# A change to a kernel

A Trainium2 kernel in Tile for eight cores. Each change is traced through the code before it is run; then its result is given, and at the end why.

## The inputs

From the reference program:

~~~python
D_MODEL = 1024
BATCH = 1
SEQ = 1024
DEPTH = 1
CHUNK = 64
N_META = 16
BLOCK = math.gcd(N_META, CHUNK)
N_MIXERS = 2
N_LAYERS_A = (DEPTH + N_MIXERS - 1) // N_MIXERS
N_LAYERS_B = DEPTH // N_MIXERS
EPS = 1e-6
D_FF = 2816
A_HEADS = 8
A_DK = D_MODEL // 2 // A_HEADS
A_DV = D_MODEL // A_HEADS
A_CONV = 4
A_QK = A_HEADS * A_DK
A_V = A_HEADS * A_DV
A_COLS = 2 * A_QK + 2 * A_V + 2 * A_HEADS
B_HEADS = 8
B_DK = 128
B_DV = D_MODEL // B_HEADS
B_F = B_HEADS * B_DK
B_I = B_HEADS * B_DV
B_COLS = 2 * B_F + 2 * B_I
kernel_name = 'hybrid_mlstm_hgrn2_macaron_trunk'
_drawn_inputs = setup_float32
def setup_float32(seed: int = 0) -> dict:
    key = jax.random.key(0)
    ks = jax.random.split(key, 16)
    f32 = jnp.float32
    x = jax.random.normal(ks[0], (BATCH, SEQ, D_MODEL), f32)
    meta_tokens = jax.random.normal(ks[1], (N_META, D_MODEL), f32)
    norm_gains = 1.0 + 0.1 * jax.random.normal(ks[2], (DEPTH, 6, D_MODEL), f32)
    ffn_w_in = jax.random.normal(ks[3], (DEPTH, 2, D_MODEL, 2 * D_FF), f32) * D_MODEL ** -0.5
    ffn_w_out = jax.random.normal(ks[4], (DEPTH, 2, D_FF, D_MODEL), f32) * D_FF ** -0.5
    a_w_in = jax.random.normal(ks[5], (N_LAYERS_A, D_MODEL, A_COLS), f32) * D_MODEL ** -0.5
    a_conv_w = jax.random.normal(ks[6], (N_LAYERS_A, A_CONV, 2 * A_QK), f32) * A_CONV ** -0.5
    a_conv_b = 0.01 * jax.random.normal(ks[7], (N_LAYERS_A, 2 * A_QK), f32)
    i_bias = 0.1 * jax.random.normal(ks[8], (N_LAYERS_A, A_HEADS), f32)
    f_bias_a = jnp.linspace(3.0, 6.0, A_HEADS, dtype=f32)[None, :] + 0.1 * jax.random.normal(ks[9], (N_LAYERS_A, A_HEADS), f32)
    a_gate_b = jnp.concatenate([i_bias, f_bias_a], axis=-1)
    a_w_out = jax.random.normal(ks[10], (N_LAYERS_A, A_V, D_MODEL), f32) * A_V ** -0.5
    b_w_in = jax.random.normal(ks[11], (N_LAYERS_B, D_MODEL, B_COLS), f32) * D_MODEL ** -0.5
    b_f_bias = 0.1 * jax.random.normal(ks[12], (N_LAYERS_B, B_F), f32)
    b_lb_raw = 0.5 * jax.random.normal(ks[13], (DEPTH, B_F), f32)
    b_g_norm = 1.0 + 0.1 * jax.random.normal(ks[14], (N_LAYERS_B, B_I), f32)
    b_w_out = jax.random.normal(ks[15], (N_LAYERS_B, B_I, D_MODEL), f32) * B_I ** -0.5
    return {'x': x, 'meta_tokens': meta_tokens, 'norm_gains': norm_gains, 'ffn_w_in': ffn_w_in,
            'ffn_w_out': ffn_w_out, 'a_w_in': a_w_in, 'a_conv_w': a_conv_w, 'a_conv_b': a_conv_b,
            'a_gate_b': a_gate_b, 'a_w_out': a_w_out, 'b_w_in': b_w_in, 'b_f_bias': b_f_bias,
            'b_lb_raw': b_lb_raw, 'b_g_norm': b_g_norm, 'b_w_out': b_w_out}
def setup_float32(seed=0):
    import zlib
    import numpy as np
    out = dict(_drawn_inputs(seed))
    spreads = {}
    factors = {'a_conv_b': 3.946}
    for name, (base, spread) in spreads.items():
        noise = np.random.default_rng([zlib.crc32(name.encode()), seed]).standard_normal(out[name].shape)
        drawn = base * np.exp(spread * noise) if base else spread * noise
        out[name] = __import__('jax').numpy.asarray(drawn.astype(out[name].dtype))
    for name, factor in factors.items():
        out[name] = (out[name] * factor).astype(out[name].dtype)
    return out
def setup_inputs():
    return {k: jnp.asarray(v).astype(jnp.bfloat16) for k, v in setup_float32(0).items()}
~~~

## The kernel

This version passes the check below. Parts that the changes do not touch are left out, as marked.

~~~python
import contextlib
import math
from concourse import mybir
import concourse.bass as bass
from concourse.libnrt import ArmIdentity
from concourse.replica_groups import get_dma_mask_from_physical
BF = mybir.dt.bfloat16
F32 = mybir.dt.float32
AF = mybir.ActivationFunctionType
ALU = mybir.AluOpType
ET = mybir.EngineType
GROUPS = [list(range(8))]
D = 1024
EPS = 1e-6
KSCALE = 8.0
NEG = -1.0e30
def core_at(arm, logical):
    return next(a.pa for a in (ArmIdentity(k, n=512) for k in range(512))
                if a.logical == logical and a.node_id_4 == arm.node_id_4)
def target(arm):
    return core_at(arm, arm.logical - arm.logical % 8)
def input_shard_spec():
    return {}
def bc(ap, axis, n):
    v = ap.unsqueeze(axis)
    shape = list(v.shape)
    shape[axis] = n
    return v.to_broadcast(shape)
def kernel(tc, ins, outs):
# ... lines 30 to 33 left out
    MT = [128, 128, 96]
    stack = contextlib.ExitStack()
    with stack:
        wp = stack.enter_context(tc.sbuf_pool(name="wp", bufs=1))
        cp = stack.enter_context(tc.sbuf_pool(name="cp", bufs=1))
        actp = stack.enter_context(tc.sbuf_pool(name="actp", bufs=1))
        work = stack.enter_context(tc.sbuf_pool(name="work", bufs=2))
        pp = stack.enter_context(tc.psum_pool(name="pp", bufs=8))
        def bank(name):
            return pp.tile([128, 512], F32, name=name, tag="bank")
        pid = nc.sync.partition_id()
        manual = contextlib.ExitStack()
        manual.enter_context(tc.manual_schedule(engines={ET.PE, ET.Activation, ET.DVE, ET.Pool}))
        ident = cp.tile([128, 128], BF, name="ident")
        identf = cp.tile([128, 128], F32, name="identf")
        ones_d = cp.tile([128, 128], BF, name="ones_d")
        ones_2d = cp.tile([128, 128], BF, name="ones_2d")
        onesf = cp.tile([128, 128], F32, name="onesf")
        eps = cp.tile([128, 1], F32, name="eps")
        mhalf = cp.tile([128, 1], F32, name="mhalf")
        tiny = cp.tile([128, 1], F32, name="tiny")
        logk = cp.tile([128, 1], F32, name="logk")
# ... lines 56 to 66 left out
        NR = [8, 8, 6]
        recv = [actp.tile([128, NR[m], 130], BF, name=f"recv{m}") for m in range(3)]
        zr = actp.tile([8, 2, 130], F32, name="zr")
        zq = actp.tile([128, 8, 130], BF, name="zq")
        vr = actp.tile([128, 8, 130], BF, name="vr")
        yr = actp.tile([128, 8, 128], BF, name="yr")
        GN = 98
        sstack = stack.enter_context(contextlib.ExitStack())
        sp_ = sstack.enter_context(tc.sbuf_pool(name="startup", bufs=1))
        ug = sp_.tile([128, 8, GN], BF, name="ug")
        gat = [sp_.tile([128, 8, 4 * GN], BF, name=f"gat{i}") for i in range(2)]
        stack_cc = stack.enter_context(contextlib.ExitStack())
        cc = stack_cc.enter_context(tc.collective(
            replica_groups=GROUPS, shared_outs=[b[:] for b in (*recv, zr, zq, vr, yr, *gat)], sems=9))
        def exchange(i, dst, src, pattern="R p S f -> S p R f", repeat=None):
            how = {"repeat": repeat} if repeat else {"rearrange": pattern}
            inc = cc.remote_dma_broadcast_einops(dst, src, remote_sem=cc.sems[i], **how)
            cc.wait_inc(cc.sems[i], inc, acquire=[dst])
        def warm(n):
            w = bank("warm")
            for _ in range(n):
                nc.tensor.matmul(w[:, 0:128], lhsT=ones_d[:], rhs=ones_d[:], start=True, stop=True, skip_group_check=True)
        warm(20)
        win0 = sp_.tile([128, 8, 2, 352], BF, name="win0")
        def xtile(name, n=128):
            return sp_.tile([128, 1024], BF, name=name, tag="xt", bufs=5)
        xt = [xtile("x0"), xtile("x1")]
        BN = [256, 4 * GN, 4 * GN]
        u1T = sp_.tile([128, 8, 256], BF, name="u1T")
# ... lines 96 to 98 left out
        graw = sp_.tile([48, 128], BF, name="graw")
        for t in range(2):
            nc.sync.dma_start(out=xt[t][:], in_=x[128 * t:128 * t + 128, :])
        nc.scalar.dma_start(out=graw[:], in_=ins["norm_gains"][0].rearrange("i (k p) -> (i k) p", p=128))
        nc.sync.dma_start(out=xg[0:96], in_=x.rearrange("(o r) d -> o r d", r=128)[2:8, bass.ds(pid * 16, 16)])
        nc.sync.dma_start(out=xg[96:98], in_=meta[bass.ds(pid * 2, 2), :])
        wsrc = ins["ffn_w_in"][0, 0].rearrange("(k p) (h f) -> p k h f", p=128, h=2)
        for k in range(4):
            for h in range(2):
                nc.sync.dma_start(out=win0[:, 2 * k:2 * k + 2, h],
                                  in_=wsrc[:, 2 * k:2 * k + 2, h, bass.ds(pid * 352, 352)])
        nc.sync.dma_start(out=xo[:], in_=x[bass.ds(pid * 128, 128), :])
        cw = cp.tile([5, 128], BF, name="cw")
        gb = cp.tile([8, 2], BF, name="gb")
        small = [(xom[0:2], meta[bass.ds(pid * 2, 2), :])]
        for g in range(2):
            small.append((gb[:, g:g + 1], ins["a_gate_b"][0, bass.ds(pid + 8 * g, 1)].partition_broadcast(8)))
        for half in range(2):
            sl = bass.ds(pid * 64 + 512 * half, 64)
            small.append((cw[0:4, 64 * half:64 * half + 64], ins["a_conv_w"][0, :, sl]))
            small.append((cw[4:5, 64 * half:64 * half + 64], ins["a_conv_b"][0:1, sl]))
        wgr = cp.tile([128, 8, 16], BF, name="wgr")
        aw = ins["a_w_in"][0].rearrange("(k p) f -> p k f", p=128)
        nc.sync.dma_start(out=wgr[:], in_=aw[:, :, 3072:3088])
        NW = 23
        last, gate = [], []
        def wload(dst, src):
            i = nc.sync.dma_start(out=dst, in_=src)
            last.append(i)
            if gate:
                tc.add_manual_dep(
                    i.ins, gate.pop().ins.name,
                    mybir.DependencyInfo(mybir.DependencyClass.Sync, mybir.DependencyReason.DATA), reason="gate")
            depth = 4 if 40 < len(last) < 73 else 5
            if len(last) > depth:
                tc.add_manual_dep(
                    i.ins, last[-1 - depth].ins.name,
                    mybir.DependencyInfo(mybir.DependencyClass.Sync, mybir.DependencyReason.DATA), reason="depth")
        def unit(name):
            return wp.tile([128, 2048], BF, name=name, tag="W", bufs=NW)
        wout1 = [[None] * 4 for _ in range(3)]
        src1 = ins["ffn_w_out"][0, 0].rearrange("(r f) d -> f r d", r=8)
        src1b = ins["ffn_w_out"][0, 0].rearrange("(r f) d -> r f d", r=8)
        for m in range(3):
            for q in range(NR[m] // 2):
                w = unit(f"wo1_{m}_{q}")[:].rearrange("p (r d) -> p r d", r=2)
                wout1[m][q] = w
                for r in range(2):
                    if m < 2:
                        wload(w[:, r], src1[128 * m:128 * m + 128, 2 * q + r])
                    else:
                        f0 = 256 + 16 * (2 * q + r)
                        wload(w[:, r], src1b[:, f0:f0 + 16])
                    if small:
                        nc.sync.dma_start(out=small[0][0], in_=small[0][1])
                        small.pop(0)
        ain = []
        for c in range(12):
            w = unit(f"ain{c}")[:].rearrange("p (k f) -> p k f", k=8)
            ain.append(w)
            for hf in range(2):
                wload(w[:, 4 * hf:4 * hf + 4], aw[:, 4 * hf:4 * hf + 4, 256 * c:256 * c + 256])
        g5 = cp.tile([128, 1024], BF, name="g5")
        nc.sync.dma_start(out=g5[:], in_=ins["norm_gains"][0, 5].partition_broadcast(128))
        aout = []
        aov = ins["a_w_out"][0].rearrange("(k p) d -> p k d", p=128)
        for q in range(4):
            w = unit(f"aout{q}")[:].rearrange("p (k d) -> p k d", k=2)
            aout.append(w)
            for j in range(2):
                wload(w[:, j], aov[:, 2 * q + j])
        win2, wout2 = {}, []
        src2 = ins["ffn_w_in"][0, 1].rearrange("(k p) (h f) -> p k h f", p=128, h=2)
        src3 = ins["ffn_w_out"][0, 1].rearrange("(f p) d -> p f d", p=128)
        def load_win2(p, qs=range(2)):
            for q in qs:
                w = unit(f"wi2_{p}_{q}")[:].rearrange("p (k h f) -> p k h f", k=4, h=2)
                win2.setdefault(p, []).append(w)
                for h in range(2):
                    wload(w[:, :, h], src2[:, 4 * q:4 * q + 4, h, 256 * p:256 * p + 256])
        def load_wout2(p):
            w = unit(f"wo2_{p}")[:].rearrange("p (f d) -> p f d", f=2)
            wout2.append(w)
            for j in range(2):
                wload(w[:, j], src3[:, 2 * p + j])
        units2 = []
        for p in range(13):
            if p < 11:
                units2 += [lambda p=p, q=q: load_win2(p, (q,)) for q in range(2)]
            if p >= 2:
                units2.append(lambda p=p: load_wout2(p - 2))
        for u in units2[:8]:
            u()
        gT = cp.tile([128, 6, 8], F32, name="gT")
        g1h = cp.tile([128, 8], F32, name="g1h")
# ... lines 194 to 196 left out
        def gains():
            nc.vector.tensor_copy(gT[:].rearrange("p a b -> p (a b)"), gpsb[:, 0:48])
            nc.vector.tensor_scalar(g1h[:], gT[:, 1], 0.5, None, ALU.mult)
            nc.vector.tensor_scalar(gT[:, 0], gT[:, 0], math.sqrt(D), None, ALU.mult)
        def norm_a(src, n, split=0):
            ss = work.tile([128, 2], F32, name="ss", bufs=9)
            rs = work.tile([128, 1], F32, name="rs", bufs=9)
            if split:
                sq = work.tile([128, 1024], BF, name="sq", bufs=1)
                nc.scalar.activation(sq[:n, 0:split], src[:, 0:split], AF.Square, accum_out=ss[:n, 0:1])
            if split < 1024:
                sqd = work.tile([128, 1024], BF, name="sqd", tag="xs", bufs=3)
                nc.vector.scalar_tensor_tensor(sqd[:n, split:1024], src[:, split:1024], 1.0, src[:, split:1024],
                                               ALU.mult, ALU.mult, accum_out=ss[:n, 1:2])
            if 0 < split < 1024:
# ... lines 212 to 218 left out
        def scale(t, src, n):
            xs[t] = work.tile([128, 1024], BF, name="xs", tag="xs", bufs=3)
            nc.vector.tensor_scalar(xs[t][:n], src, rs[t][:n], None, ALU.mult)
        def trans(t, n):
            tp = bank("tp")
            tps[t] = tp[:].bitcast(BF).rearrange("p (k t) -> p k t", k=8)
            for k in range(8):
                nc.tensor.transpose(tps[t][:, k, 0:n], xs[t][:n, 128 * k:128 * k + 128], ident[:n, :n])
        def evac(t, k0=0, k1=8):
            nc.vector.tensor_copy(u1T[:, k0:k1, 128 * t:128 * t + 128], tps[t][:, k0:k1])
        def fold(k):
            nc.vector.tensor_scalar(win0[:, k], win0[:, k], gT[:, 0, k:k + 1], None, ALU.mult)
        acts = [actp.tile([128, 8, 130], BF, name=f"act{m}", tag=f"act{m}") for m in range(3)]
        def piece_mm(m, b, pg, pu, k):
            M = MT[m]
            rhs = u1T[:, k] if b == 0 else gat[k // 4][:, 4 * b - 4:4 * b, GN * (k % 4):GN * (k % 4) + GN]
            for h, ps in ((0, pg), (1, pu)):
                nc.tensor.matmul(ps[:M, 0:BN[b]], lhsT=win0[:, k, h, 128 * m:128 * m + M], rhs=rhs,
                                 start=(k == 0), stop=(k == 7))
        def piece_ev(m, b, pg, pu):
            M = MT[m]
            sg = work.tile([128, 512], BF, name="sg", bufs=3)
# ... lines 241 to 255 left out
        def b0_mm(k):
            for m in range(3):
                piece_mm(m, 0, *b0[m], k)
# ... lines 259 to 295 left out
        xoT = cp.tile([128, 8, 130], BF, name="xoT")
# ... lines 297 to 306 left out
        def prep_res(n):
            rg = work.tile([128, 8, 130], BF, name="rg", tag="rg", bufs=1)
            rsq = work.tile([128, 8, 130], BF, name="rsq", tag="rsq", bufs=1)
            return rg, rsq
        def res_sum(rsq, n):
            sp = bank("sa")
            for d in range(8):
                nc.tensor.matmul(sp[:, 0:n], lhsT=ones_d[:], rhs=rsq[:, d, 0:n], start=(d == 0), stop=(d == 7))
            A = work.tile([128, 130], F32, name="A", tag="A", bufs=2)
            return A, lambda: nc.vector.tensor_scalar(A[:, 0:n], sp[:, 0:n], EPS, None, ALU.add)
        YG = [(0, 2), (2, 4), (4, 6), (6, 7), (7, 8)]
        DY = [(j, d - a) for j, (a, b) in enumerate(YG) for d in range(a, b)]
        def post_norm(mm, ybanks, gy, gu, res, rg, A, n, name):
            ysq = work.tile([128, 8, 130], BF, name="ysq", bufs=1)
            yg = work.tile([128, 8, 130], BF, name="yg", bufs=1)
            yx = work.tile([128, 8, 130], BF, name="yx", bufs=1)
            ygq = work.tile([128, 8, 130], BF, name="ygq", bufs=1)
            ygg = work.tile([128, 8, 130], BF, name="ygg", bufs=1)
            sp = bank("sums")
            sq = bank("sumq")
            def sumq(j):
                for d in range(*YG[j]):
                    nc.tensor.matmul(sq[:, 0:n], lhsT=ones_d[:], rhs=ysq[:, d, 0:n],
                                     start=(d == 0), stop=(d == 7), skip_group_check=True)
            def sums(j):
                for i, (st, src) in enumerate(((ones_2d, yx), (ones_d, ygq))):
                    for d in range(*YG[j]):
                        nc.tensor.matmul(sp[:, n * i:n * i + n], lhsT=st[:], rhs=src[:, d, 0:n],
                                         start=(d == 0 and i == 0), stop=(d == 7), skip_group_check=True)
            t = work.tile([128, 8, 130], BF, name="tt", bufs=1)
            ln = work.tile([128, 130], F32, name="ln")
            w = work.tile([128, 130], BF, name="w")
            r = work.tile([128, 130], BF, name="r")
            tq = work.tile([128, 130], F32, name="tq")
            last = len(YG) - 1
            def sl(j):
                return slice(*YG[j])
            def first(j):
                d0, d1 = YG[j]
                v = ybanks[j][:, 0:(d1 - d0) * n].rearrange("p (d t) -> p d t", t=n)
                nc.scalar.activation(ysq[:, sl(j), 0:n], v, AF.Square)
                nc.vector.tensor_tensor(yg[:, sl(j), 0:n], v, bc(gy[:, sl(j)], 2, n), ALU.mult)
            def second(j):
                if j == last:
                    nc.vector.tensor_tensor(ygq[:, sl(j), 0:n], yg[:, sl(j), 0:n], yg[:, sl(j), 0:n], ALU.mult)
                else:
                    nc.scalar.activation(ygq[:, sl(j), 0:n], yg[:, sl(j), 0:n], AF.Square)
                nc.vector.tensor_tensor(yx[:, sl(j), 0:n], yg[:, sl(j), 0:n], res[:, sl(j)], ALU.mult)
                nc.gpsimd.tensor_tensor(ygg[:, sl(j), 0:n], yg[:, sl(j), 0:n], bc(gu[:, sl(j)], 2, n), ALU.mult)
# ... lines 356 to 373 left out
            def tmul(eng, d0, d1):
                eng.tensor_tensor(t[:, d0:d1, 0:n], rg[:, d0:d1, 0:n], bc(w[:, 0:n], 1, d1 - d0), ALU.mult)
            def tadd(eng, d0, d1):
                eng.tensor_tensor(t[:, d0:d1, 0:n], t[:, d0:d1, 0:n], ygg[:, d0:d1, 0:n], ALU.add)
            s2 = work.tile([128, 130], F32, name="s2")
# ... lines 379 to 390 left out
            ln2 = work.tile([128, 130], F32, name="ln2")
            rho = cp.tile([128, n], BF, name="rho" + name)
# ... lines 393 to 395 left out
            rr = work.tile([128, 130], F32, name="rr")
            nc.scalar.activation(rr[:, 0:n], ln[:, 0:n], AF.Exp, scale=-1.0)
            h = cp.tile([128, 8, n], BF, name="h" + name)
            def h_fn():
                nc.vector.tensor_tensor(h[:], yg[:, :, 0:n], bc(r[:, 0:n], 1, 8), ALU.mult)
                nc.vector.tensor_tensor(h[:], h[:], res, ALU.add)
                A = work.tile([128, 130], F32, name="A", tag="A", bufs=2)
                nc.vector.tensor_tensor(A[:, 0:n], s2[:, 0:n], rr[:, 0:n], ALU.mult)
                return h, A
            return (h_fn, t, rho)
        sstack.close()
        mstack = stack.enter_context(contextlib.ExitStack())
        mx = mstack.enter_context(tc.sbuf_pool(name="mx", bufs=1, reuse_waits="tile"))
        cmask = mx.tile([128, 128], BF, name="cmask")
        nc.gpsimd.memset(cmask[:], 0.0)
        nc.gpsimd.affine_select(cmask[:], cmask[:], [[1, 128]], ALU.is_ge, -NEG, base=0, channel_multiplier=-1)
        sup = mx.tile([128, 128], F32, name="sup")
        nc.gpsimd.memset(sup[:], 1.0)
        nc.gpsimd.affine_select(sup[:], sup[:], [[1, 128]], ALU.is_gt, 0.0, base=0, channel_multiplier=-1)
        sel8 = mx.tile([128, 8, 128], BF, name="sel8")
        nc.vector.tensor_copy(sel8[:], bc(identf[:, 0:8], 2, 128))
        def padded(name, cols, dt, rows=0):
            t = mx.tile([128, cols], dt, name=name)
            nc.gpsimd.memset(t[rows:128] if rows else t[:], 0.0)
            return t
# ... lines 421 to 436 left out
        gbf = mx.tile([8, 2], F32, name="gbf")
        nc.vector.tensor_copy(gbf[:], gb[:])
        zero8 = mx.tile([128, 130], F32, name="zero8")
# ... lines 440 to 443 left out
        cwc = mx.tile([128, 5], F32, name="cwc")
        nc.vector.tensor_copy(cwc[:], cwpb[:, 0:5])
        cdiag = mx.tile([128, 4, 128], BF, name="cdiag")
        for j in range(4):
            nc.vector.tensor_scalar(cdiag[:, j], ident[:], cwc[:, j:j + 1], None, ALU.mult)
        v1 = mx.tile([128, 8, 129], BF, name="v1")
# ... lines 450 to 452 left out
        z = mx.tile([128, 3 + 16 + 1024], BF, name="z")
        nc.vector.memset(z[:, 0:3], 0.0)
        yb = [bank(f"yb{j}") for j in range(len(YG))]
        def out1_mm(m, r, d):
            nc.tensor.matmul(
                yb[DY[d][0]][:, 130 * DY[d][1]:130 * DY[d][1] + 130],
                lhsT=wout1[m][r // 2][:, r % 2, 128 * d:128 * d + 128], rhs=recv[m][:, r],
                start=(m == 0 and r == 0 and DY[d][1] == 0), stop=(m == 2 and r == NR[2] - 1), skip_group_check=True)
# ... lines 461 to 471 left out
        def out1_last(j):
            for r in range(NR[2]):
                for d in range(*YG[j]):
                    out1_mm(2, r, d)
        h1_fn, t1, rho1 = post_norm(out1_last, yb, g1h, gT[:, 2], xoT[:], rg, A1, 130, "1")
        u2 = cp.tile([128, 8, 130], BF, name="u2")
        zg = mx.tile([16, 130], F32, name="zg")
        def gates():
            zg_ps = bank("zg")
            for k in range(8):
                nc.tensor.matmul(zg_ps[:, 0:130], lhsT=wg[:, k], rhs=t1[:, k], start=(k == 0), stop=(k == 7))
            nc.vector.tensor_tensor(zg[:], zg_ps[0:16, 0:130], rho1[0:16], ALU.mult)
            exchange(3, zr[:], zg[:], "R (S g) f -> S R g f")
        def proj(dst_ps, c0, j, n, u=u2):
            for k in range(8):
                nc.tensor.matmul(dst_ps, lhsT=ain[c0 + j // 2][:, k, 128 * (j % 2):128 * (j % 2) + 128],
                                 rhs=u[:, k, 0:n], start=(k == 0 and j % 2 == 0), stop=(k == 7), skip_group_check=True)
        gi = mx.tile([8, 130], F32, name="gi")
        gf = mx.tile([8, 130], F32, name="gf")
        ga = mx.tile([8, 130], F32, name="ga")
        lf = mx.tile([8, 130], F32, name="lf")
        bl = blz[0:8]
        al = mx.tile([8, 130], F32, name="al")
        cl = mx.tile([8, 130], F32, name="cl")
        ap = apz[0:8]
        mb = mbz[0:8]
        off = mx.tile([8, 2], F32, name="off")
        cx = mx.tile([8, 2], F32, name="cx")
        am = amz[0:8, 0:16].rearrange("p (a b) -> p a b", b=2)
        dg = dgz[0:8].rearrange("p (a b) -> p a b", b=8)
        Es = mx.tile([128, 16], F32, name="Es")
        Ej = mx.tile([8, 8], F32, name="Ej")
        Ec = mx.tile([8, 1], F32, name="Ec")
        Mr = Mrz[0:8]
        Gr = Grz[0:8]
        col = mx.tile([128, 8], F32, name="col")
        amc = mx.tile([16, 1], F32, name="amc")
        ws = mx.tile([128, 8], F32, name="ws")
        wsm = mx.tile([16, 1], F32, name="wsm")
        dec = mx.tile([128, 8], F32, name="dec")
        Gc = mx.tile([128, 8], BF, name="Gc")
        emm = mx.tile([128, 8], F32, name="emm")
        W = mx.tile([128, 8, 128], BF, name="W")
        G = mx.tile([64, 8, 128], BF, name="G")
        id8 = identf[0:8, 0:8]
        E = Es[:, 7:16]
        def copy(eng, dst, src):
            if eng is nc.scalar:
                nc.scalar.activation(dst, src, AF.Copy)
            else:
                eng.tensor_copy(dst, src)
        zs = actp.tile([128, 8, 130], BF, name="zs", tag="act0")
        def qk_mm(b, u):
            ps = bank("qk")
            def mm(k):
                for jj in range(2):
                    j = 2 * b + jj
                    nc.tensor.matmul(ps[:, 130 * jj:130 * jj + 130], lhsT=ain[j // 2][:, k, 128 * (j % 2):128 * (j % 2) + 128],
                                     rhs=u[:, k], start=(k == 0 and jj == 0), stop=(k == 7), skip_group_check=True)
            return ps, mm
        def qk_all(b, u):
            ps, mm = qk_mm(b, u)
            for k in range(8):
                mm(k)
            return ps
        def qk_ev(b, ps, scaled):
            po = 64 * (b // 2)
            h0 = 4 * (b % 2)
            for odd in range(2):
                hs = slice(64 * odd, 64 * odd + 64)
                src = ps[hs, 0:260].rearrange("p (j t) -> p j t", t=130)
                dst = zs[po:po + 64, h0 + odd:h0 + odd + 3:2]
                if scaled:
                    nc.vector.tensor_tensor(dst, src, bc(rho1[hs], 1, 2), ALU.mult)
                else:
                    copy(nc.scalar, dst, src)
        qraw = mx.tile([128, 260], BF, name="qraw")
        def qk_ev_pool(b):
            po = 64 * (b // 2)
            h0 = 4 * (b % 2)
            for odd in range(2):
                hs = slice(64 * odd, 64 * odd + 64)
                nc.gpsimd.tensor_tensor(zs[po:po + 64, h0 + odd:h0 + odd + 3:2], qraw[hs].rearrange("p (j t) -> p j t", t=130),
                                        bc(rho1[hs], 1, 2), ALU.mult)
        vs = actp.tile([128, 8, 130], BF, name="vs", tag="act1")
        def v_part(b, eng, mid=lambda: None):
            ps = bank("vp")
            for jj in range(2):
                proj(ps[:, 130 * jj:130 * jj + 130], 4, 2 * b + jj, 130)
                if jj == 0:
                    mid()
            copy(eng, vs[:, 2 * b:2 * b + 2], ps[:, 0:260].rearrange("p (j t) -> p j t", t=130))
# ... lines 564 to 596 left out
        def off_mm():
            nc.tensor.matmul(offp[0:8, 1:2], lhsT=sup[0:8, 0:8], rhs=bl[:, 127:128], start=True, stop=False, skip_group_check=True)
            nc.tensor.matmul(offp[0:8, 1:2], lhsT=onesf[0:8, 0:8], rhs=bl[:, 129:130], start=False, stop=True, skip_group_check=True)
            nc.tensor.matmul(offp[0:8, 0:1], lhsT=sup[0:8, 0:8], rhs=bl[:, 129:130], start=False, stop=True, skip_group_check=True)
# ... lines 601 to 628 left out
        for hf in range(2):
            nc.gpsimd.tensor_copy(z[:, 19 + 512 * hf:531 + 512 * hf].rearrange("p (r t) -> p r t", r=4), zq[:, 4 * hf:4 * hf + 4, 0:128])
        exchange(5, vr[:], vs[:])
        mps = []
        def w_mask(hf):
            mp = bank("mp")
            mps.append(mp)
            nc.tensor.matmul(mp[:], lhsT=ident[:], rhs=bc(cmask[:], 1, 4), start=True, stop=False, skip_group_check=True)
        def w_mm(hf):
            for c in range(4):
                nc.tensor.matmul(mps[hf][:, 128 * c:128 * c + 128], lhsT=sel8[:, 4 * hf + c], rhs=Mrz[:],
                                 start=False, stop=True, skip_group_check=True)
        def w_exp(hf, cs=range(4)):
            for c in cs:
                nc.scalar.activation(W[:, 4 * hf + c], mps[hf][:, 128 * c:128 * c + 128], AF.Exp, scale=-1.0,
                                     bias=col[:, 4 * hf + c:4 * hf + c + 1])
# ... lines 645 to 648 left out
        def conv(dst_ps, n, t0):
            for j in range(4):
                nc.tensor.matmul(dst_ps, lhsT=cdiag[:, j], rhs=z[:, t0 + j:t0 + j + n], start=(j == 0), stop=(j == 3))
        sgo = actp.tile([128, 8, 128], BF, name="sgo", tag="sgo")
        ogs = {}
        def og_half(j):
            b, jj = divmod(j, 2)
            if b not in ogs:
                ogs[b] = bank("og")
            proj(ogs[b][:, 128 * jj:128 * jj + 128], 8, j, 128)
        def og_ev(b):
            nc.scalar.activation(sgo[:, 2 * b:2 * b + 2].rearrange("p a t -> p (a t)"), ogs[b][:, 0:256], AF.Tanh, scale=0.5)
# ... lines 661 to 673 left out
        for hf in range(2):
# ... lines 675 to 684 left out
        kw = mx.tile([128, 8, 64], BF, name="kw")
        kwm = kwmz[0:16, 0:64]
        PT = mx.tile([128, 8, 128], BF, name="PT")
        S = [mx.tile([64, 129], F32, name=f"S{c}") for c in range(8)]
# ... lines 689 to 696 left out
        sps = []
        def kt_part(hf):
            for c in range(4):
                i = 4 * hf + c
                nc.tensor.transpose(ktps[hf][:, 128 * c:128 * c + 128], kT[:, 16 + 128 * i:144 + 128 * i], ident[:])
        def kw_part(hf):
            hs = slice(4 * hf, 4 * hf + 4)
            nc.vector.tensor_tensor(kw[:, hs], ktps[hf][:, 0:512].rearrange("p (c f) -> p c f", c=4)[:, :, 0:64], bc(ws[:, hs], 2, 64), ALU.mult)
        def vt_part(hf):
            for c in range(4 * hf, 4 * hf + 4):
                nc.tensor.transpose(vtp[:, 128 * c:128 * c + 128], vr[:, c, 0:128], ident[:])
        def v1_part(hf, eng):
            copy(eng, v1[:, 4 * hf:4 * hf + 4, 0:128], vtp[:, 512 * hf:512 * hf + 512].rearrange("p (c f) -> p c f", c=4))
        def score(hf):
            sp = bank("sp")
            for c in range(4 * hf, 4 * hf + 4):
                nc.tensor.matmul(sp[:, 128 * (c % 4):128 * (c % 4) + 128], lhsT=kT[:, 16 + 128 * c:144 + 128 * c], rhs=qTv[:, c],
                                 start=(c % 4 == 0), stop=True, skip_group_check=True)
            return sp
        spb = mx.tile([128, 4, 128], BF, name="spb")
        def sp_ev():
            nc.scalar.activation(spb[:].rearrange("p c t -> p (c t)"), sps[0][:], AF.Copy)
        def pt_part0(c):
            nc.gpsimd.tensor_tensor(PT[:, c:c + 2], spb[:, c:c + 2], W[:, c:c + 2], ALU.mult)
        def pt_part1(c):
            nc.vector.tensor_tensor(PT[:, c:c + 2], sps[1][:, 128 * (c - 4):128 * (c - 2)].rearrange("p (c t) -> p c t", c=2),
                                    W[:, c:c + 2], ALU.mult)
        def qg_part(hf):
            hs = slice(4 * hf, 4 * hf + 4)
            nc.gpsimd.tensor_tensor(qg[:, hs], qT[:, hs], G[:, hs], ALU.mult)
        def dview(c, rows=64):
            if c in (-1, 6):
                o = 128 if c < 0 else 257
                return mt[0:rows, o:o + 129]
            return dps[c // 3][0:rows, 129 * (c % 3):129 * (c % 3) + 129]
        def delta(c):
            if c in (0, 3):
                dps.append(bank("dp"))
            lhsT, rhs = (kwmz[:], vmz[:]) if c < 0 else (kw[:, c:c + 2].rearrange("p a f -> p (a f)"), v1[:, c])
            nc.tensor.matmul(dview(c, 128), lhsT=lhsT, rhs=rhs, start=(c in (-1, 0, 3)), stop=True, skip_group_check=True)
        def state(c):
            last = c == 7
            dst = Sb[:, c] if last else S[c][:]
            if c == 0:
                nc.vector.tensor_copy(dst, dview(-1))
            else:
                nc.vector.scalar_tensor_tensor(dst, S[c - 1][:], dec[0:64, c - 1:c], dview(c - 1), ALU.mult, ALU.add)
        def state_b(c, eng=nc.scalar):
            copy(eng, Sb[:, c], S[c][:])
# ... lines 746 to 793 left out
        yT = actp.tile([128, 8, 128], BF, name="yT", tag="act0")
        ytok = mx.tile([128, 8, 128], BF, name="ytok")
        den = mx.tile([128, 8], F32, name="den")
# ... lines 797 to 825 left out
        def out_tp(g):
            c0, c1 = grp[g]
            ytpb = bank("ytp")[:].bitcast(BF).rearrange("p (c t) -> p c t", c=8)
            for c in range(c0, c1):
                nc.tensor.transpose(ytpb[:, c], ytok[:, c], ident[:])
            if g == 1:
                yt_last.append(nc.scalar.activation(yT[:, c0:c1], ytpb[:, c0:c1], AF.Copy))
            else:
                nc.vector.tensor_copy(yT[:, c0:c1], ytpb[:, c0:c1])
# ... lines 835 to 863 left out
        def sig(b):
            bs = slice(2 * b, 2 * b + 2)
            (nc.gpsimd if b == 3 else nc.vector).tensor_scalar(sgo[:, bs], sgo[:, bs], 0.5, 0.5, ALU.mult, ALU.add)
# ... lines 867 to 870 left out
        mstack.close()
        fx = stack.enter_context(tc.sbuf_pool(name="fx", bufs=1, reuse_waits="tile"))
        nc.scalar.preload_act_table_set("natural_log_exp_and_others")
        yo = actp.tile([128, 8, 128], BF, name="yo", tag="act1")
# ... lines 875 to 877 left out
        def out_proj(j):
            for k in range(8):
                for d in range(*YG[j]):
                    o = 128 * DY[d][1]
                    nc.tensor.matmul(ob[j][:, o:o + 128], lhsT=aout[k // 2][:, k % 2, 128 * d:128 * d + 128],
                                     rhs=yo[:, k], start=(k == 0 and o == 0), stop=(k == 7), skip_group_check=True)
        h2_fn, t3, rho3 = post_norm(out_proj, ob, gT[:, 3], gT[:, 4], h1[:, :, 0:128], rg, A2, 128, "2")
        nc.scalar.preload_act_table_set("silu_and_others")
        h2, _ = h2_fn()
        act2 = fx.tile([128, 22, 128], BF, name="act2")
        y2 = [bank("y2a"), bank("y2b"), bank("y2c")]
        YC = [slice(0, 512), slice(512, 768), slice(768, 1024)]
        def in2(p):
            pg, pu = bank("pg2"), bank("pu2")
            for k in range(8):
                for f in range(2):
                    for h, ps in ((0, pg), (1, pu)):
                        nc.tensor.matmul(ps[:, 128 * f:128 * f + 128], lhsT=win2[p][k // 4][:, k % 4, h, 128 * f:128 * f + 128],
                                         rhs=t3[:, k, 0:128], start=(k == 0 and f == 0), stop=(k == 7), skip_group_check=True)
            gr = work.tile([128, 2, 128], BF, name="gr")
            ur = work.tile([128, 2, 128], BF, name="ur")
            rho = bc(rho3[:], 1, 2)
            nc.vector.tensor_tensor(gr[:], pg[:, 0:256].rearrange("p (f t) -> p f t", f=2), rho, ALU.mult)
            nc.vector.tensor_tensor(ur[:], pu[:, 0:256].rearrange("p (f t) -> p f t", f=2), rho, ALU.mult)
            nc.scalar.activation(gr[:], gr[:], AF.Silu)
            nc.vector.tensor_tensor(act2[:, 2 * p:2 * p + 2], gr[:], ur[:], ALU.mult)
        def out2(p, banks=range(3)):
            for b in banks:
                for f in range(2):
                    nc.tensor.matmul(y2[b][:, 0:YC[b].stop - YC[b].start], lhsT=act2[:, 2 * p + f], rhs=wout2[p][:, f, YC[b]],
                                     start=(p == 0 and f == 0), stop=(p == 10 and f == 1))
        h2t = fx.tile([128, 1024], BF, name="h2t")
        fa = [fx.tile([128, 1024], BF, name=f"fa{r}") for r in range(7)]
        for f in fa:
            nc.gpsimd.memset(f[:], 0.0)
        stack_cc.close()
        cc2 = stack.enter_context(tc.collective(replica_groups=GROUPS, shared_outs=[f[:] for f in fa], sems=14))
        nc.vector.tensor_scalar(g5[:], g5[:], 0.5, None, ALU.mult)
        for p in range(11):
            in2(p)
            if p == 2:
                h2p = bank("h2p")
                h2pb = h2p[:].bitcast(BF)
                for k in range(8):
                    nc.tensor.transpose(h2pb[:, 128 * k:128 * k + 128], h2[:, k], ident[:])
                nc.vector.tensor_copy(h2t[:], h2pb)
            if p >= 2:
                out2(p - 2)
        nc.scalar.preload_act_table_set("natural_log_exp_and_others")
        for b in range(3):
            out2(9, (b,))
            out2(10, (b,))
        ss2 = fx.tile([128, 3], F32, name="ss2")
        rs2 = fx.tile([128, 1], F32, name="rs2")
        fin = fx.tile([128, 1024], BF, name="fin")
        y5 = fx.tile([128, 1024], BF, name="y5")
        def fin_sq(b):
            n = YC[b].stop - YC[b].start
            sq = work.tile([128, 1024], BF, name="sq", bufs=1)
            nc.scalar.activation(sq[:, 0:n], y2[b][:, 0:n], AF.Square, accum_out=ss2[:, b:b + 1])
        def fin_y5(b):
            nc.vector.tensor_tensor(y5[:, YC[b]], y2[b][:, 0:YC[b].stop - YC[b].start], g5[:, YC[b]], ALU.mult)
        fin_sq(0)
        fin_y5(0)
        fin_sq(1)
        fin_y5(1)
        fin_sq(2)
        nc.vector.reduce_sum(rs2[:], ss2[:], axis=mybir.AxisListType.X)
        nc.scalar.activation(rs2[:], rs2[:], AF.Ln, scale=1.0 / D, bias=eps[:])
        nc.scalar.activation(rs2[:], rs2[:], AF.Exp, scale=-0.5)
        fin_y5(2)
        sl = [slice(0, 640), slice(640, 1024)]
        nc.vector.tensor_scalar(fin[:, sl[0]], y5[:, sl[0]], rs2[:], None, ALU.mult)
        nc.scalar.activation(fin[:, sl[1]], y5[:, sl[1]], AF.Copy, scale=rs2[:])
        for hf in range(2):
            nc.vector.tensor_tensor(fin[:, sl[hf]], fin[:, sl[hf]], h2t[:, sl[hf]], ALU.add)
        ranks = range(1, 8)
        for arm in tc.SwitchCoreId([ET.Pool]):
            rank = arm.logical % 8
            if rank:
                to = target(arm)
                for i in range(2):
                    cc2.remote_dma(fa[rank - 1][:, sl[i]], fin[:, sl[i]], remote_sem=cc2.sems[7 * i + rank - 1], pid=to.pnc,
                                   routing_id=to.rid, dma_engine_mask=get_dma_mask_from_physical(arm.pa.phys, to.phys))
            else:
                cc2.wait_entry_barrier(synchronizes=[f[:] for f in fa])
                for i in range(2):
                    for r in ranks:
                        mask = get_dma_mask_from_physical(core_at(arm, arm.logical + r).phys, arm.pa.phys)
                        cc2.wait_inc(cc2.sems[7 * i + r - 1], mask.bit_count(), acquire=[fa[r - 1][:, sl[i]]])
        for i in range(2):
            nc.sync.dma_start(out=out[0:128, sl[i]], in_=fin[:, sl[i]])
        for i in range(2):
            for r in ranks:
                (nc.scalar if r % 2 else nc.sync).dma_start(out=out[128 * r:128 * r + 128, sl[i]], in_=fa[r - 1][:, sl[i]])
        manual.close()
~~~

## The check

Each version is built for the chip and then run in the instruction-level simulator with its race detector on. The run must end, and the outputs must be finite and agree with the reference within bounds. A version can fail by a data race, a semaphore race, a deadlock, NaN or inf, wrong values, a read of memory that it has not written, or a refusal by the build. The simulator fills memory that was never written with NaN and refuses most reads of bytes that still belong to an earlier tile. Tile gives a tile its slot at its first write; tiles of one tag take their slots in the order in which the code first writes them, while other ready work may be reordered; a deadlock over slots is found when the kernel is built. The race detector takes semaphore waits and drains, with what follows from them, as order. Queue order serves between TensorE's matmuls and transposes, except in the row-tile case below; on another engine it does not order a compute instruction's write after an earlier compute instruction's read, whatever the distance. It also counts as data races, when nothing orders them, two engines on one PSUM bank and 32-partition quadrant, reads included; two matmuls from different row tiles of one tiling mode into one bank and quadrant; and two Pool instructions in which different Q7 cores both read or both write the same 16 partitions, the cores being counted from each operand's start partition. A wait on an engine's compute instruction covers its earlier compute instructions. Most reads of SBUF or PSUM bytes last written under another tensor's name are refused, padding included.

## Change 1, to the kernel above

~~~diff
--- before.py
+++ after.py
@@ -120,7 +120,7 @@
         wgr = cp.tile([128, 8, 16], BF, name="wgr")
         aw = ins["a_w_in"][0].rearrange("(k p) f -> p k f", p=128)
         nc.sync.dma_start(out=wgr[:], in_=aw[:, :, 3072:3088])
-        NW = 23
+        NW = 18
         last, gate = [], []
         def wload(dst, src):
             i = nc.sync.dma_start(out=dst, in_=src)
@@ -158,8 +158,9 @@
             ain.append(w)
             for hf in range(2):
                 wload(w[:, 4 * hf:4 * hf + 4], aw[:, 4 * hf:4 * hf + 4, 256 * c:256 * c + 256])
-        g5 = cp.tile([128, 1024], BF, name="g5")
-        nc.sync.dma_start(out=g5[:], in_=ins["norm_gains"][0, 5].partition_broadcast(128))
+        dq = bass.ds(pid % 4 * 256, 256)
+        g5 = cp.tile([128, 256], BF, name="g5")
+        nc.sync.dma_start(out=g5[:], in_=ins["norm_gains"][0, 5, dq].partition_broadcast(128))
         aout = []
         aov = ins["a_w_out"][0].rearrange("(k p) d -> p k d", p=128)
         for q in range(4):
@@ -176,17 +177,16 @@
                 win2.setdefault(p, []).append(w)
                 for h in range(2):
                     wload(w[:, :, h], src2[:, 4 * q:4 * q + 4, h, 256 * p:256 * p + 256])
-        def load_wout2(p):
-            w = unit(f"wo2_{p}")[:].rearrange("p (f d) -> p f d", f=2)
+        def load_wout2(q):
+            n = min(8, 22 - 8 * q)
+            w = unit(f"wo2_{q}")[:].rearrange("p (f d) -> p f d", f=8)
             wout2.append(w)
-            for j in range(2):
-                wload(w[:, j], src3[:, 2 * p + j])
+            wload(w[:, 0:n], src3[:, 8 * q:8 * q + n, dq])
         units2 = []
-        for p in range(13):
-            if p < 11:
-                units2 += [lambda p=p, q=q: load_win2(p, (q,)) for q in range(2)]
-            if p >= 2:
-                units2.append(lambda p=p: load_wout2(p - 2))
+        for p in range(11):
+            units2 += [lambda p=p, q=q: load_win2(p, (q,)) for q in range(2)]
+            if p >= 8:
+                units2.append(lambda p=p: load_wout2(p - 8))
         for u in units2[:8]:
             u()
         gT = cp.tile([128, 6, 8], F32, name="gT")
@@ -884,9 +884,12 @@
         h2_fn, t3, rho3 = post_norm(out_proj, ob, gT[:, 3], gT[:, 4], h1[:, :, 0:128], rg, A2, 128, "2")
         nc.scalar.preload_act_table_set("silu_and_others")
         h2, _ = h2_fn()
-        act2 = fx.tile([128, 22, 128], BF, name="act2")
-        y2 = [bank("y2a"), bank("y2b"), bank("y2c")]
-        YC = [slice(0, 512), slice(512, 768), slice(768, 1024)]
+        PF = [(0, 3), (3, 6), (6, 9), (9, 11)]
+        act2 = [fx.tile([128, 2 * (b - a), 128], BF, name=f"act2_{a}") for a, b in PF]
+        actq = [fx.tile([128, 4, 2 * (b - a), 128], BF, name=f"actq{a}") for a, b in PF]
+        YW = 258
+        ybuf = [fx.tile([128, 2, 4, YW], BF, name=f"ybuf{a}") for a in range(4)]
+        hbuf = [fx.tile([128, 2, 1024], BF, name=f"hbuf{a}") for a in range(4)]
         def in2(p):
             pg, pu = bank("pg2"), bank("pu2")
             for k in range(8):
@@ -900,19 +903,41 @@
             nc.vector.tensor_tensor(gr[:], pg[:, 0:256].rearrange("p (f t) -> p f t", f=2), rho, ALU.mult)
             nc.vector.tensor_tensor(ur[:], pu[:, 0:256].rearrange("p (f t) -> p f t", f=2), rho, ALU.mult)
             nc.scalar.activation(gr[:], gr[:], AF.Silu)
-            nc.vector.tensor_tensor(act2[:, 2 * p:2 * p + 2], gr[:], ur[:], ALU.mult)
-        def out2(p, banks=range(3)):
-            for b in banks:
-                for f in range(2):
-                    nc.tensor.matmul(y2[b][:, 0:YC[b].stop - YC[b].start], lhsT=act2[:, 2 * p + f], rhs=wout2[p][:, f, YC[b]],
-                                     start=(p == 0 and f == 0), stop=(p == 10 and f == 1))
-        h2t = fx.tile([128, 1024], BF, name="h2t")
-        fa = [fx.tile([128, 1024], BF, name=f"fa{r}") for r in range(7)]
-        for f in fa:
-            nc.gpsimd.memset(f[:], 0.0)
+            i = min(p // 3, 3)
+            f = 2 * (p - PF[i][0])
+            nc.vector.tensor_tensor(act2[i][:, f:f + 2], gr[:], ur[:], ALU.mult)
+        h2t = actp.tile([128, 1024], BF, name="h2t", tag="act0")
+        for a in range(4):
+            nc.gpsimd.memset(hbuf[a][:], 0.0)
+            nc.vector.memset(ybuf[a][:], 0.0)
         stack_cc.close()
-        cc2 = stack.enter_context(tc.collective(replica_groups=GROUPS, shared_outs=[f[:] for f in fa], sems=14))
-        nc.vector.tensor_scalar(g5[:], g5[:], 0.5, None, ALU.mult)
+        shared = [b[:] for b in (*actq, *ybuf, *hbuf)]
+        cc2 = stack.enter_context(tc.collective(replica_groups=GROUPS, shared_outs=shared, sems=9))
+        def send(arm, to, dst, src, sem):
+            cc2.remote_dma(dst, src, remote_sem=sem, pid=to.pnc, routing_id=to.rid,
+                           dma_engine_mask=get_dma_mask_from_physical(arm.pa.phys, to.phys))
+        def lanes(arm, ranks):
+            base = arm.logical - arm.logical % 8
+            return sum(get_dma_mask_from_physical(core_at(arm, base + r).phys, arm.pa.phys).bit_count() for r in ranks)
+        def arms():
+            for arm in tc.SwitchCoreId([ET.Pool]):
+                rank = arm.logical % 8
+                yield arm, rank, arm.logical - rank
+        def quad_send(i):
+            for arm, rank, base in arms():
+                for j in range(1, 4):
+                    send(arm, core_at(arm, base + (rank ^ j)), actq[i][:, rank % 4], act2[i][:], cc2.sems[i])
+                nc.gpsimd.tensor_copy(actq[i][:, rank % 4], act2[i][:])
+        def quad_wait(i):
+            for arm, rank, base in arms():
+                cc2.wait_inc(cc2.sems[i], lanes(arm, [rank ^ j for j in range(1, 4)]), acquire=[actq[i][:]])
+        def to_root(sem, dst, src, acquire):
+            for arm, rank, base in arms():
+                if rank:
+                    send(arm, target(arm), dst(rank), src, sem)
+                else:
+                    nc.gpsimd.tensor_copy(dst(0), src)
+                    cc2.wait_inc(sem, lanes(arm, range(1, 8)), acquire=acquire)
         for p in range(11):
             in2(p)
             if p == 2:
@@ -921,53 +946,68 @@
                 for k in range(8):
                     nc.tensor.transpose(h2pb[:, 128 * k:128 * k + 128], h2[:, k], ident[:])
                 nc.vector.tensor_copy(h2t[:], h2pb)
-            if p >= 2:
-                out2(p - 2)
+                quad_send(0)
+            if p == 5:
+                quad_send(1)
+                quad_wait(0)
+            if p == 8:
+                quad_send(2)
+                quad_wait(1)
+        quad_send(3)
+        quad_wait(2)
         nc.scalar.preload_act_table_set("natural_log_exp_and_others")
-        for b in range(3):
-            out2(9, (b,))
-            out2(10, (b,))
-        ss2 = fx.tile([128, 3], F32, name="ss2")
-        rs2 = fx.tile([128, 1], F32, name="rs2")
-        fin = fx.tile([128, 1024], BF, name="fin")
-        y5 = fx.tile([128, 1024], BF, name="y5")
-        def fin_sq(b):
-            n = YC[b].stop - YC[b].start
+        y2 = [bank(f"y2{a}") for a in range(4)]
+        def out2(a, i):
+            f0, f1 = (2 * f for f in PF[i])
+            for f in range(f0, f1):
+                nc.tensor.matmul(y2[a][:, 0:256], lhsT=actq[i][:, a, f - f0], rhs=wout2[f // 8][:, f % 8],
+                                 start=(f == 0), stop=(f == 21))
+        yb = [fx.tile([128, YW], BF, name=f"yb{a}") for a in range(4)]
+        def send_y(a):
             sq = work.tile([128, 1024], BF, name="sq", bufs=1)
-            nc.scalar.activation(sq[:, 0:n], y2[b][:, 0:n], AF.Square, accum_out=ss2[:, b:b + 1])
-        def fin_y5(b):
-            nc.vector.tensor_tensor(y5[:, YC[b]], y2[b][:, 0:YC[b].stop - YC[b].start], g5[:, YC[b]], ALU.mult)
-        fin_sq(0)
-        fin_y5(0)
-        fin_sq(1)
-        fin_y5(1)
-        fin_sq(2)
-        nc.vector.reduce_sum(rs2[:], ss2[:], axis=mybir.AxisListType.X)
-        nc.scalar.activation(rs2[:], rs2[:], AF.Ln, scale=1.0 / D, bias=eps[:])
-        nc.scalar.activation(rs2[:], rs2[:], AF.Exp, scale=-0.5)
-        fin_y5(2)
-        sl = [slice(0, 640), slice(640, 1024)]
-        nc.vector.tensor_scalar(fin[:, sl[0]], y5[:, sl[0]], rs2[:], None, ALU.mult)
-        nc.scalar.activation(fin[:, sl[1]], y5[:, sl[1]], AF.Copy, scale=rs2[:])
-        for hf in range(2):
-            nc.vector.tensor_tensor(fin[:, sl[hf]], fin[:, sl[hf]], h2t[:, sl[hf]], ALU.add)
-        ranks = range(1, 8)
-        for arm in tc.SwitchCoreId([ET.Pool]):
-            rank = arm.logical % 8
+            nc.scalar.activation(sq[:, 0:256], y2[a][:, 0:256], AF.Square,
+                                 accum_out=yb[a][:].bitcast(F32)[:, YW // 2 - 1:YW // 2])
+            nc.vector.scalar_tensor_tensor(yb[a][:, 0:256], y2[a][:, 0:256], 0.5, g5[:], ALU.mult, ALU.mult)
+            to_root(cc2.sems[5 + a], lambda r: ybuf[a][:, r // 4, r % 4], yb[a][:], [ybuf[a][:]])
+        def finish(a):
+            rs2 = fx.tile([128, 2], F32, name="rs2", bufs=2)
+            ssv = ybuf[a][:].rearrange("p q s c -> p (q s c)").bitcast(F32).rearrange("p (q s c) -> p q s c", q=2, s=4)
+            nc.vector.reduce_sum(rs2[:], ssv[:, :, :, YW // 2 - 1], axis=mybir.AxisListType.X)
+            nc.scalar.activation(rs2[:], rs2[:], AF.Ln, scale=1.0 / D, bias=eps[:])
+            nc.scalar.activation(rs2[:], rs2[:], AF.Exp, scale=-0.5)
+            for q in range(2):
+                fin = fx.tile([128, 1024], BF, name="fin", bufs=2)
+                fv = fin[:].rearrange("p (s c) -> p s c", s=4)
+                if q == 0:
+                    nc.vector.tensor_scalar(fv, ybuf[a][:, q, :, 0:256], rs2[:, q:q + 1], None, ALU.mult)
+                else:
+                    nc.scalar.activation(fv, ybuf[a][:, q, :, 0:256], AF.Copy, scale=rs2[:, q:q + 1])
+                nc.vector.tensor_tensor(hbuf[a][:, q], hbuf[a][:, q], fin[:], ALU.add)
+                r = 128 * (4 * q + a)
+                (nc.scalar if q else nc.sync).dma_start(out=out[r:r + 128, :], in_=hbuf[a][:, q])
+        for i in range(3):
+            out2(0, i)
+        for i in range(3):
+            out2(1, i)
+        quad_wait(3)
+        for arm, rank, base in arms():
             if rank:
-                to = target(arm)
-                for i in range(2):
-                    cc2.remote_dma(fa[rank - 1][:, sl[i]], fin[:, sl[i]], remote_sem=cc2.sems[7 * i + rank - 1], pid=to.pnc,
-                                   routing_id=to.rid, dma_engine_mask=get_dma_mask_from_physical(arm.pa.phys, to.phys))
+                send(arm, target(arm), hbuf[rank % 4][:, rank // 4], h2t[:], cc2.sems[4])
             else:
-                cc2.wait_entry_barrier(synchronizes=[f[:] for f in fa])
-                for i in range(2):
-                    for r in ranks:
-                        mask = get_dma_mask_from_physical(core_at(arm, arm.logical + r).phys, arm.pa.phys)
-                        cc2.wait_inc(cc2.sems[7 * i + r - 1], mask.bit_count(), acquire=[fa[r - 1][:, sl[i]]])
-        for i in range(2):
-            nc.sync.dma_start(out=out[0:128, sl[i]], in_=fin[:, sl[i]])
-        for i in range(2):
-            for r in ranks:
-                (nc.scalar if r % 2 else nc.sync).dma_start(out=out[128 * r:128 * r + 128, sl[i]], in_=fa[r - 1][:, sl[i]])
+                nc.gpsimd.tensor_copy(hbuf[0][:, 0], h2t[:])
+                cc2.wait_inc(cc2.sems[4], lanes(arm, range(1, 8)), acquire=[h[:] for h in hbuf])
+        out2(0, 3)
+        send_y(0)
+        out2(1, 3)
+        send_y(1)
+        finish(0)
+        for i in range(4):
+            out2(2, i)
+        send_y(2)
+        finish(1)
+        for i in range(4):
+            out2(3, i)
+        send_y(3)
+        finish(2)
+        finish(3)
         manual.close()
~~~

### Trace

1. Hunks, in order.
 - `NW` goes 23 to 18 (tag "W", 4096 bytes a slot).
 - `g5` becomes [128, 256], sliced by `dq`.
 - `load_wout2` loads 8 feature blocks × 256 columns; `units2` is reordered.
 - `act2` is split in four; `actq`, `ybuf` and `hbuf` are new; `fa`, `y5` and `ss2` go; `h2t` moves to tag "act0".
 - `cc2` has 9 semaphores, with helpers for sending and waiting.
 - The `in2` loop gets `quad_send` and `quad_wait`.
 - The tail becomes `out2`, `send_y`, `finish` on four banks `y2{a}`.

2. Slots of tag "W". Units: wout1 4+4+3 = 11, ain 12, aout 4, win2 22, wout2 3, so 52. With 18 slots unit 18 (`ain7`) needs `wo1_0_0` released. That unit is read by `out1_mm(0, ...)`, which needs `recv` and early loads only, all issued before the ain loads; the seven `small` loads drain inside the 22 wout1 trips. The last unit, 51 (`wo2_2`), needs unit 33 (`wi2_3_0`), read by `in2(3)`. No reader of an earlier unit waits for a later load. The consumer of `units2[8:]` is left out; the first eight are now win2 p = 0..3, still loads that need no wout2.

3. Does wout2 index right? q = 0, 1: n = 8, 8·256 = 2048 columns, the tile exactly. q = 2: n = 6, f 16..21. `out2` reads `wout2[f // 8][:, f % 8]`, at most [2][:, 5], which is loaded.

4. Space, since the growth is large. fx: act2 5632, actq 22528, ybuf 16512, hbuf 16384, yb 2064, rs2 16, fin 4096 = 67232 bytes. Freed elsewhere: 5·4096 + 1536 = 22016. Printed totals with 32-byte padding: W 73728, cp about 12288, actp about 21280, work about 38208, fx about 67392, sum about 212896. The usable space is about 208 KiB. That is within a few hundred bytes, and tiles on left-out lines (`piece_ev`, for one) could add to it or share tags. The padding rule alone moves the sum by about a kilobyte. The total cannot be formed exactly, so this stays a real risk of refusal rather than a finding.

5. `act2` and `actq` indices. p = 0: i = 0, f = 0; p = 5: i = 1, f = 4; p = 10: i = 3, f = 2, and block 3 has four features. `out2` takes `f0, f1` = 18, 22 for i = 3 and reads f − 18 = 0..3. In bounds. Slot `rank % 4` of `actq[i]` gets that core's tokens: three slots by remote writes from `rank ^ j`, j = 1..3, the fourth by `nc.gpsimd.tensor_copy`. rank 5 pairs with 4, 7 and 6, so quads stay 0-3 and 4-7. All four slots are written before the read.

6. Semaphores. `sems[0..3]` serve the quads, 4 `hbuf`, 5..8 y. Each is waited on once per receiving core, for the total of all senders' lanes (`lanes` uses the same mask call as `send`). A single wait for the whole sum cannot be met by a subset. No index exceeds 8.

7. Entry barrier: the removed block had `cc2.wait_entry_barrier(synchronizes=...)` on rank 0. Does its loss let a peer write early? There rank 0 sent nothing, while senders called `remote_dma` with no printed barrier. Now rank 0 sends too, in `quad_send(0)`, before any of its waits, as `exchange` in `cc` does with only a send and a `wait_inc`. `ybuf` and `hbuf` are memset ahead of the collective that names them in `shared_outs`. How `remote_dma` emits its barrier inside each arm is builder behaviour not shown; nothing printed contradicts it.

8. Could `actq`, not memset, lie over mx bytes still in use? The yr exchange needs every core's yT, so each core's ytok work is finished before yr is complete, and h2 and `in2` follow it. mx work is over by the time a peer sends. The fx pool also carries `reuse_waits="tile"`.

9. Deadlock? Pool order is send 0, send 1, wait 0, send 2, wait 1, send 3, wait 2, wait 3, h2t, y0..y3. Every wait comes after all of a core's sends of that number. act2 is produced by PE, ACT and DVE without Pool. Only rank 0 waits on `to_root`, and peers need nothing from rank 0 beyond its quad sends. On DVE `finish(0)` follows `send_y(1)`, and its wait needs only sem 5. No cycle.

10. PSUM. Four y2 banks are first written after the last pg2/pu2 and h2p; eight slots suffice. Each bank holds one group, start at f = 0, stop at f = 21. Partial groups in banks 0 and 1 overlap in time, but the Trainium skill's PSUM page confines a `first_mm` clear to its own bank. ACT and DVE both read `y2[a]`; Tile orders same-bank pairs.

11. `yb` bytes. `accum_out` goes to F32 column 128 = bytes 512..515, and DVE writes 0..511. The send of `yb[:]` covers 516 bytes, all written. In `finish`, 2064 bf16 become 1032 fp32, split 2·4·129; index 128 is the sum of squares. `reduce_sum` gives [128, 2] in fp32. The VectorE instruction has one PSUM tensor input (`y2`), the other (`g5`) in SBUF: legal. The second binding of `yb` comes after all calls of `out1_mm`.

12. Values. Rank r computes columns 256·(r % 4), as `dq` says, for tokens of rank 4·(r // 4) + a, and lands in `ybuf[a][:, r // 4, r % 4]`. `finish` writes rows 128·(4q + a), and `hbuf[rank % 4][:, rank // 4]` matches. The 0.5 formerly in g5 is in `scalar_tensor_tensor`; the squares are taken unscaled as before. On other ranks zeros give Ln(EPS), finite, times 0.

13. `h2t` on tag "act0" takes the slot of `yT`, whose sends are over before yr is complete; 2048 of 2080 bytes are used and all are written by `tensor_copy(h2t[:], h2pb)` at p = 2, before Pool sends it. fin and rs2 rotate over two slots with ordinary releases.

14. Weighing: indices, lanes, slots and order all close. The riskiest new access is the remote write to `actq`, closed by the shared `cc2` entry and `quad_wait`'s `acquire=[actq[i][:]]`. The space total is the chief remaining doubt, then the barrier inside the arms. The forecast is that it passes.

Verdict before the run: it passes the check (chance of passing: 66 in 100).

### Result

The version produced NaN or inf.

~~~text
concourse.bass_interp.WorkerFailure: Worker process crashed during simulation: 1 (exit code 1), 3 (exit code 1), 4 (exit code 1), 6 (exit code 1), 7 (exit code 1), 8 (exit code 1)
Worker 1 raised bass_rust.NonfiniteError: yb1_11956 has 3 nan elements, 0.009084302325581396%
(The other workers' errors are in this exception's `raised`, and on stderr.)
~~~

## Trying a fix

Worker 1's message counts 3 NaN elements in `yb1`; 0.009084302325581396% is 3 of 33024 = 128·258, so the whole tile was read as BF, as `send_y(1)` does with `yb[a][:]`. The other workers' texts are not printed. Step 11 checked only that the bytes are written. Columns 256 and 257 hold one fp32 sum of squares from `accum_out`. As BF, its low 16 bits are an arbitrary pattern, and about one pattern in 128 has an all-ones exponent: NaN or inf though the sum is finite. Change 1 set this off by declaring `yb` and `ybuf` BF. The repair must transfer the bytes under a type in which all are valid. As F32, a pair's exponent is that of its odd BF element, which is finite, and column 128 is the real sum. Declaring both tiles F32 also mends rank 0's `tensor_copy` and keeps the sum's precision; the BF view is taken only for the 256 y columns.

~~~diff
--- before.py
+++ after.py
@@ -888,6 +888,6 @@
         act2 = [fx.tile([128, 2 * (b - a), 128], BF, name=f"act2_{a}") for a, b in PF]
         actq = [fx.tile([128, 4, 2 * (b - a), 128], BF, name=f"actq{a}") for a, b in PF]
-        YW = 258
-        ybuf = [fx.tile([128, 2, 4, YW], BF, name=f"ybuf{a}") for a in range(4)]
+        YW = 129
+        ybuf = [fx.tile([128, 2, 4, YW], F32, name=f"ybuf{a}") for a in range(4)]
         hbuf = [fx.tile([128, 2, 1024], BF, name=f"hbuf{a}") for a in range(4)]
         def in2(p):
@@ -963,15 +963,15 @@
                 nc.tensor.matmul(y2[a][:, 0:256], lhsT=actq[i][:, a, f - f0], rhs=wout2[f // 8][:, f % 8],
                                  start=(f == 0), stop=(f == 21))
-        yb = [fx.tile([128, YW], BF, name=f"yb{a}") for a in range(4)]
+        yb = [fx.tile([128, YW], F32, name=f"yb{a}") for a in range(4)]
         def send_y(a):
             sq = work.tile([128, 1024], BF, name="sq", bufs=1)
             nc.scalar.activation(sq[:, 0:256], y2[a][:, 0:256], AF.Square,
-                                 accum_out=yb[a][:].bitcast(F32)[:, YW // 2 - 1:YW // 2])
-            nc.vector.scalar_tensor_tensor(yb[a][:, 0:256], y2[a][:, 0:256], 0.5, g5[:], ALU.mult, ALU.mult)
+                                 accum_out=yb[a][:, YW - 1:YW])
+            nc.vector.scalar_tensor_tensor(yb[a][:].bitcast(BF)[:, 0:256], y2[a][:, 0:256], 0.5, g5[:], ALU.mult, ALU.mult)
             to_root(cc2.sems[5 + a], lambda r: ybuf[a][:, r // 4, r % 4], yb[a][:], [ybuf[a][:]])
         def finish(a):
             rs2 = fx.tile([128, 2], F32, name="rs2", bufs=2)
-            ssv = ybuf[a][:].rearrange("p q s c -> p (q s c)").bitcast(F32).rearrange("p (q s c) -> p q s c", q=2, s=4)
-            nc.vector.reduce_sum(rs2[:], ssv[:, :, :, YW // 2 - 1], axis=mybir.AxisListType.X)
+            yv = ybuf[a][:].rearrange("p q s c -> p (q s c)").bitcast(BF).rearrange("p (q s c) -> p q s c", q=2, s=4)
+            nc.vector.reduce_sum(rs2[:], ybuf[a][:, :, :, YW - 1], axis=mybir.AxisListType.X)
             nc.scalar.activation(rs2[:], rs2[:], AF.Ln, scale=1.0 / D, bias=eps[:])
             nc.scalar.activation(rs2[:], rs2[:], AF.Exp, scale=-0.5)
@@ -980,7 +980,7 @@
                 fv = fin[:].rearrange("p (s c) -> p s c", s=4)
                 if q == 0:
-                    nc.vector.tensor_scalar(fv, ybuf[a][:, q, :, 0:256], rs2[:, q:q + 1], None, ALU.mult)
+                    nc.vector.tensor_scalar(fv, yv[:, q, :, 0:256], rs2[:, q:q + 1], None, ALU.mult)
                 else:
-                    nc.scalar.activation(fv, ybuf[a][:, q, :, 0:256], AF.Copy, scale=rs2[:, q:q + 1])
+                    nc.scalar.activation(fv, yv[:, q, :, 0:256], AF.Copy, scale=rs2[:, q:q + 1])
                 nc.vector.tensor_tensor(hbuf[a][:, q], hbuf[a][:, q], fin[:], ALU.add)
                 r = 128 * (4 * q + a)
~~~

All reads of the packed rows become F32 with finite values, and BF reads cover only y columns. Byte sizes stay 516 and 4128, so space and slots do not move, and semaphore counts are unchanged. The new risk is small: rank 0's Pool copy carries BF pairs as fp32 and must keep their bits. Faults after `send_y(1)`, such as a race in `finish` or over the shared buffers, could have been hidden; the printed order shows none. Chance of passing: 80 in 100.

The patched version passed the check.

The run confirms that the typed read of the packed rows was the fault and shows no second one; the patched version was not run on a chip. It moves the same bytes, so it only quiets the check, and gives up no overlap. Rank 0's F32 copy was not tested apart. "About one pattern in 128" is false: 256 of 65536, one in 256. "Step 11 checked only that the bytes are written" is false too: it also checked fp32 index 128.

## Why change 1 failed

The deciding rule comes from the message: finiteness is counted over elements of the type in which the tile is read, whether or not any arithmetic uses them. NaN alone, without inf, takes 254 of 65536 low halves, about half a partition per tile on average if all patterns are equally likely. Before the change `ss2` was an F32 tile that was never sent, and the sends carried `fin`, whose elements were all real bf16 values.

On a chip the send moves bytes and `finish` reads the sum through an F32 view, so no arithmetic uses the NaN pattern: only the checker objects.

The trace in hindsight. Step 11 went wrong. It assumed that bytes which are written and later read through the right view are acceptable. It never asked what those four bytes are as two elements of a BF tile, although `BF` in the declaration and `bitcast(F32)` in `accum_out` stand in print, and the check lists NaN or inf as a failure.

Step 9 is also false in its model: it puts "wait 0", "wait 1" into the Pool order. By default `wait_inc` executes nothing and holds no engine; later accesses of the `acquire=` buffers wait. Its remark that the wait of `finish(0)` "needs only sem 5" is false as well: `finish(0)` also reads and writes `hbuf[0]`, which is in the `acquire=` list of the wait on `cc2.sems[4]`. The conclusion of no cycle was borne out by the patched version.

Step 13 says that the sends of `yT` are over before `yr` is complete. That does not follow: a full count for `yr` on one core shows that the pushes to that core have landed, not that its own pushes to its peers are over. The slot of tag "act0" rests on the release of `yT`, and the run raised nothing against it.

Step 4 weighed a space refusal, which step 14 called the chief remaining doubt; the simulation started, so the build accepted the space. Step 14 therefore ranked the wrong risk.

To carry over. When a change packs fp32 values into a bf16 tile through a bitcast, look at the packed bytes in each type in which a copy, a send or another instruction reads them: read as bf16, the low half of a finite fp32 can be NaN or inf for this check. Declaring the tile F32 and viewing its finite bf16 part by bitcast avoids it.
